# A change to a kernel

A Trainium2 kernel in raw Bass. Each change is traced through the code before it is run; then its result is given, and at the end why.

## The inputs

From the reference program:

~~~python
D_MODEL = 2048
BATCH = 1
SEQ = 256
DEPTH = 1
DEC_BATCH = 8
DEC_SEQ = 8
PAST_LEN = 2048
PAGE_SIZE = 128
N_META = 16
MIX_WIDTH = D_MODEL
GLA_WIDTH = MIX_WIDTH // 2
GLA_HEADS = 4
GLA_DV = GLA_WIDTH // GLA_HEADS
GLA_DK = GLA_DV // 2
GLA_KEY_WIDTH = GLA_HEADS * GLA_DK
GLA_RANK = 16
GLA_GATE_NORM = 16.0
GLA_CHUNK = 64
S5_WIDTH = MIX_WIDTH - GLA_WIDTH
S5_GROUP = 16
S5_GROUPS = S5_WIDTH // S5_GROUP
S5_STATE = 64
N_GROUPS = 4
EXPERTS_PER_GROUP = 8
N_EXPERTS = N_GROUPS * EXPERTS_PER_GROUP
EXPERT_HIDDEN = D_MODEL // 4
TOP_K = 2
EXPERT_BLOCK = 128
EPS = 1e-6
IN_COLS = 2 * GLA_KEY_WIDTH + 2 * GLA_WIDTH + GLA_RANK + S5_WIDTH
kernel_name = 'hymba_gla_s5_hmoe_step'
~~~

The reference program's inputs, by name, type and shape:

~~~text
x_prompt: float32 [1, 256, 2048]
x_sample: float32 [8, 8, 2048]
state_gla: float32 [1, 8, 4, 128, 256]
state_s5_re: float32 [1, 8, 64, 64]
state_s5_im: float32 [1, 8, 64, 64]
meta: float32 [16, 2048]
g_mix: float32 [1, 2048]
w_in: float32 [1, 2048, 4112]
w_gk2: float32 [1, 16, 512]
b_gk: float32 [1, 512]
g_gla: float32 [1, 4, 256]
lam_re: float32 [1, 64, 64]
lam_im: float32 [1, 64, 64]
log_dt: float32 [1, 64]
s5_b_re: float32 [1, 64, 64, 16]
s5_b_im: float32 [1, 64, 64, 16]
s5_c_re: float32 [1, 64, 16, 64]
s5_c_im: float32 [1, 64, 16, 64]
d_skip: float32 [1, 64, 16]
w_glu: float32 [1, 1024, 1024]
b_glu: float32 [1, 1024]
w_out: float32 [1, 2048, 2048]
g_ffn: float32 [1, 2048]
w_rg: float32 [1, 2048, 4]
b_rg: float32 [1, 4]
w_re: float32 [1, 4, 2048, 8]
b_re: float32 [1, 4, 8]
w_gate: float32 [1, 32, 2048, 512]
w_up: float32 [1, 32, 2048, 512]
w_down: float32 [1, 32, 512, 2048]
g_final: float32 [2048]
~~~

## The kernel

This version passes the check below. Parts that the changes do not touch are left out, as marked.

~~~python
import math
from contextlib import ExitStack
import concourse.bass as bass
from concourse import mybir
F32 = mybir.dt.float32
I32 = mybir.dt.int32
U32 = mybir.dt.uint32
BF16 = mybir.dt.bfloat16
ALU = mybir.AluOpType
ACT = mybir.ActivationFunctionType
AX = mybir.AxisListType
D = 2048
# ... lines 13 to 32 left out
SPC = CL // DSEQ
NG, EPG, NE, HID = 4, 8, 32, 512
CAP = 32
EPR = 4
SLOTS = EPR * CAP
NA = 2 * TO
NOVF = (NA - 1) // (CAP + 1)
# ... lines 40 to 42 left out
NOP = (NOVF + EPR - 1) // EPR
# ... lines 44 to 94 left out
def build(nc, A):
    ctx = ExitStack()
    with ctx:
# ... lines 98 to 100 left out
        ps = ctx.enter_context(nc.psum_tensor("ps", [128, 8, 512], F32))
# ... lines 102 to 196 left out
        S = r.take(H, DV)
# ... lines 198 to 250 left out
        ovexp = r.take(EPR * NOP).bitcast(I32)
        novf = r.take(1).bitcast(I32)
# ... lines 253 to 271 left out
        ovcmp = r.take(EPR * NOP, NE)
        ovf = r.take(EPR * NOP)
# ... lines 274 to 364 left out
        rows_named, row_known, rows_loaded = sem("rows_named"), sem("row_known"), sem("rows_loaded")
# ... lines 366 to 374 left out
        sc_done = sem("sc_done")
        sc_added = sem("sc_added")
        last_added = sem("last_added")
        gains_loaded = sem("gains_loaded")
        spread_copied = sem("spread_copied")
        small_done = sem("small_done")
# ... lines 381 to 384 left out
        gains_spread, gfin_ready = sem("gains_spread"), sem("gfin_ready")
# ... lines 386 to 419 left out
        def _(sp):
# ... lines 421 to 424 left out
            def load_chunk(n):
# ... lines 426 to 434 left out
                elif kind == "out":
# ... lines 436 to 489 left out
            def expert_weights(e, first, pieces, fine=False):
                step = 1 if fine else 2
                for j in pieces[::step]:
# ... lines 493 to 497 left out
                    if not fine:
                        used += 2 if j < 8 else 1
                    if first is not None:
                        sp.wait_ge(weights_used, 12 * first + (used - 12))
                    sp.dma_start(arena[:, 2048 * j:2048 * (j + step)],
                                 src[bass.ds(e, 1), :, 2048 * at:2048 * (at + step)].rearrange("e p n -> (e p) n"))\
                        .then_inc(piece_loaded[j], 16)
            sp.wait_ge(st_added, 2 * st_count(NCH))
            sp.dma_start(A["new_gla_prompt"][0, 0].rearrange("h k v -> k h v"), S).then_inc(s_stored, 16)
            for i in range(2):
                sp.dma_start(A["new_gla_sample"][0, SPC * i:SPC * i + SPC].rearrange("s h k v -> k s h v"), sstate[i])\
                    .then_inc(states_stored, 16)
            def store_rows(c):
                cols = slice(256 * c, 256 * c + 256)
                sp.wait_ge(h_added, 3 * c + 2)
                sp.dma_start(hn_rows[0:SEQ, cols].rearrange("(t p) d -> p t d", p=128), hrow[:, 0:2, cols]).then_inc(hn_stored, 16)
                sp.wait_ge(h_added, 3 * c + 3)
                sp.dma_start(hn_rows[SEQ:TO, cols], hrow[0:NS, 2, cols]).then_inc(hn_stored, 16)
            for i in range(2, 8):
                load_chunk(CIDX[("out", i)])
                if i == 2:
                    sp.wait_ge(mix_gla, 2 * (NCH - 1))
                    sp.wait_ge(states_stored, 32)
                if i < 5:
                    expert_weights(0, None, range(4 * i - 8, 4 * i - 4))
                if i == 6:
                    sp.wait_ge(s_stored, 16)
                    sp.wait_ge(hl_copied, 2)
                    sp.wait_ge(wr_ready, 2)
                    sp.wait_ge(piece_loaded[8], 16)
                    sp.wait_ge(piece_loaded[10], 16)
                    down = A["w_down"][0, 1].rearrange("(p k) n -> p (k n)", k=4)
                    sp.dma_start(arena[:, at_d + 6144:at_d + 6144 + 4096], down[:, 0:4096]).then_inc(piece_loaded[8], 16)
                    sp.dma_start(next_down[2], down[:, 4096:6144]).then_inc(piece_loaded[10], 16)
                store_rows(i - 2)
            store_rows(6)
            store_rows(7)
            sp.wait_ge(wout_done, 24)
            sp.dma_start(next_down[3], A["w_down"][0, 1].rearrange("(p k) n -> p (k n)", k=4)[:, 6144:8192])\
                .then_inc(piece_loaded[11], 16)
            sp.wait_ge(piece_loaded[2], 16)
            sp.dma_start(next_first[1], A["w_up"][0, 1].rearrange("(p k) n -> p (k n)", k=KT)[:, 0:2048])\
                .then_inc(piece_loaded[2], 16)
            sp.wait_ge(logits_done, 1)
            sp.wait_ge(h_ss, 24)
            sp.wait_ge(piece_loaded[0], 16)
            sp.dma_start(next_first[0], A["w_gate"][0, 1].rearrange("(p k) n -> p (k n)", k=KT)[:, 0:2048])\
                .then_inc(piece_loaded[0], 16)
            expert_weights(1, 1, [1, 3, 4, 6, 5, 7], True)
            sp.wait_ge(piece_loaded[0], 32)
            sp.wait_ge(piece_loaded[2], 32)
            expert_weights(2, 1, [0, 2], True)
            expert_weights(2, 2, [1, 3], True)
            expert_weights(2, 2, [4, 5, 6, 7])
# ... lines 552 to 561 stand in the diff
                        e = sp.value_load(ovexp[0:1, bass.ds(EPR * o + i, 1)], min_val=0, max_val=NE - 1)
                        expert_weights(e, EPR * o + (NE - EPR + i), range(12))
                sp.nop()
            for i in range(EPR):
                order = [0, 2, 1, 3, 4, 6, 5, 7, 8, 9, 10, 11] if i == EPR - 1 else range(12)
                expert_weights(NE - EPR + i, EPR * n_over + (NE - EPR + i), order, i == EPR - 1)
            outs = [A["y_prompt"][0, 0:128, :], A["y_prompt"][0, 128:256, :], A["y_sample"].rearrange("b t d -> (b t) d")]
            for t in range(3):
                sp.wait_ge(fin_ready, t + 1)
                sp.dma_start(outs[t], hn[0:TR[t], t, :]).then_inc(y_stored, 16)
            sp.wait_ge(y_scattered, 32)
        @block.gpsimd
        def _(pool):
            gp = nc.gpsimd
            st = Steps(pool, pool_steps)
            def keep(ap, pattern, base, mult, count=masks_made):
                st.sync()
                return gp.affine_select(out=ap, in_=ap, compare_op=ALU.is_ge, fill=0.0, base=base,
                                        pattern=pattern, channel_multiplier=mult)
            st(gp.memset(ident, 1.0))
            st(keep(ident, [[-1, 128]], 0, 1))
            st.sync()
            keep(ident, [[1, 128]], 0, -1).then_inc(ident_made, 1)
            def mul(o, a, b):
                st(gp.tensor_tensor(o, a, b, ALU.mult))
            def add(o, a, b):
                st(gp.tensor_tensor(o, a, b, ALU.add))
            def sub(o, a, b):
                st(gp.tensor_tensor(o, a, b, ALU.subtract))
            pool.wait_ge(prm_ready, 1)
            pool.wait_ge(dt_ready, 1)
            mul(pr(X), pr(LR), pr(DT))
            mul(pr(TH), pr(LI), pr(DT))
            mul(pr(T1), pr(LR), pr(LR))
            mul(pr(T2), pr(LI), pr(LI))
            st.sync()
            gp.tensor_tensor(pr(DEN), pr(T1), pr(T2), ALU.add).then_inc(arg_ready, 1)
            st(gp.tensor_scalar(pr(N_), pr(TH), 1.0 / (2 * math.pi), MAGIC, ALU.mult, ALU.add))
            st.sync()
            st(gp.tensor_scalar(pr(N_), pr(N_), -MAGIC, None, ALU.add))
            st.sync()
            st(gp.tensor_scalar(pr(T1), pr(N_), TWO_PI_1, None, ALU.mult))
            st(gp.tensor_scalar(pr(T2), pr(N_), TWO_PI_2, None, ALU.mult))
            st.sync()
            sub(pr(R_), pr(TH), pr(T1))
            st.sync()
            st(gp.tensor_scalar(pr(T1), pr(N_), TWO_PI_3, None, ALU.mult))
            sub(pr(R_), pr(R_), pr(T2))
            st.sync()
            sub(pr(R_), pr(R_), pr(T1))
            st.sync()
            st(gp.tensor_scalar(pr(R_), pr(R_), 3.1415925, -3.1415925, ALU.min, ALU.max))
            st.sync()
            st(gp.tensor_scalar(pr(T1), pr(R_), 0.0, None, ALU.min))
# ... lines 616 to 653 left out
            for m in (qT, kT):
                st(gp.memset(m[:, 0, :, 0:CL if m is qT else PADT], 0.0))
# ... lines 656 to 722 left out
            for lvl, (tab, w) in enumerate([(None, 0), (Bt, 1), (Bt, 2), (At, 1), (At, 2), (At, 4), (At, 8), (At, 16)]):
# ... lines 724 to 726 left out
                if tab is not None:
# ... lines 728 to 811 left out
            pool.wait_ge(row_known, 1)
# ... lines 813 to 818 left out
            for m in range(1, NROUND):
                pool.wait_ge(row_known, m + 1)
# ... lines 821 to 835 left out
        def _(act):
# ... lines 837 to 917 left out
            def evacuate(p):
# ... lines 919 to 928 left out
                elif kind == "a":
                    act.wait_ge(xn_turned, 12)
                    sc.activation(aT, src, ACT.Copy).then_inc(proj_read, 1)
                elif kind in "qkv":
# ... lines 933 to 945 left out
                elif kind == "gk":
# ... lines 947 to 952 left out
                elif kind == "r":
# ... lines 954 to 1026 left out
                act.wait_ge(hl_turned, i + 1)
                sc.activation(hlT[:, 3 * i:3 * i + 3, :], ps[:, 2 + i, 0:384].rearrange("p (a b) -> p a b", b=128),
                              ACT.Copy).then_inc(hl_copied, 1)
            load_table(ACT.Sqrt)
            act.wait_ge(stores, 6 * 16)
            for i in range(8):
                for t in range(3):
                    act.wait_ge(h_added, 3 * i + t + 1)
                    if 3 * i + t:
                        act.wait_ge(h_ss, 3 * i + t)
                    sc.activation(hjunk[0:TR[t]], hrow[0:TR[t], t, 256 * i:256 * i + 256], ACT.Square,
                                  accum_out=ssp[0:TR[t], t, i:i + 1]).then_inc(h_ss, 1)
                for k in range(2):
                    act.wait_ge(hn_turned, 2 * i + k + 1)
                    sc.activation(hT[i % 2][:, k, :], ps[:, 2 + k, 0:TO], ACT.Copy).then_inc(hnT_ready, 1)
            act.wait_ge(logits_done, 1)
            sc.activation(logT[:, 1], ps[64:64 + NL, 7, 0:TO], ACT.Copy).then_inc(logitsT_ready, 1)
            act.wait_ge(h_rstd, 1)
            sc.activation(hss[:, 0:3], hss[:, 0:3], ACT.Sqrt).then_inc(h_rstd, 1)
            def scale_h(t):
                sc.activation(hn[0:TR[t], t, :], hrow[0:TR[t], t, :], ACT.Copy, scale=tok[0:TR[t], t, 1:2])\
                  .then_inc(hn_ready, 1)
            load_table(ACT.Exp)
            for i in range(2):
                act.wait_ge(ex_in, i + 1)
                x_ = (x4.rearrange("p t g -> p (t g)"), x1.rearrange("p t g -> p (t g)"))[i]
                sc.activation(x_, x_, ACT.Exp).then_inc(ex_out, 1)
            def expert(m, i, inputs, last=False):
                n = EPR * m + i
                if isinstance(n, int) and n == 0:
                    act.wait_ge(small_done, 1)
                act.wait_ge(gu_turned, n + 1)
                sc.activation(Hs, gate_up(i)[:, :, 0, :], ACT.Silu).then_inc(silu_ready, 1)
                if last:
                    return
                first = isinstance(m, int) and m == 0
                if first and i == 0:
                    return
                act.wait_ge(weights_used, 12 * (n + 1))
                if not first:
                    act.wait_ge(sc_done, 6 * m)
                for i_ in (0, 1) if first and i == 1 else (i,):
                    for x in range(2):
                        sc.activation(Os[CAP * i_:CAP * i_ + CAP, 512 * x:512 * x + 512],
                                      ps[CAP * x:CAP * x + CAP, 6 + i_ % 2, :], ACT.Copy).then_inc(out_a, 1)
            def copy_gains(quarters):
                for x in quarters:
                    act.wait_ge(gains_spread, x + 1)
                    sc.activation(gfin[:, 512 * x:512 * x + 512], ps[:, 2 + x % 2, :], ACT.Copy).then_inc(gfin_ready, 1)
            load_table(ACT.Silu)
            expert(0, 0, 0)
            expert(0, 1, None)
            act.wait_ge(h_rstd, 3)
            for t in range(3):
# ... lines 1081 to 1092 stand in the diff
                    for i in range(1, EPR):
                        expert(o + (NROUND - 1), i, None)
                act.nop()
            def token_root(t):
                act.wait_ge(last_added, 2 * (t + 1))
                sc.activation(hn[0:TR[t], t, :], hrow[0:TR[t], t, :], ACT.Square, accum_out=ssum[0:TR[t], 8 + t:9 + t])\
                  .then_inc(fin_rstd[t], 1)
                act.wait_ge(fin_ss[t], 1)
                sc.activation(ssum[0:TR[t], 8 + t:9 + t], ssum[0:TR[t], 8 + t:9 + t], ACT.Sqrt).then_inc(fin_rstd[t], 1)
            m_last = n_over + (NROUND - 1)
            expert(m_last, 0, m_last)
            expert(m_last, 1, None)
            copy_gains((0, 1))
            expert(m_last, 2, None)
            copy_gains((2, 3))
            load_table(ACT.Sqrt)
            for t in range(3):
                token_root(t)
            load_table(ACT.Silu)
            act.wait_ge(hsel_done, 1)
            sc.activation(hsel, ps[:, 6, :], ACT.Copy).then_inc(hsel_copied, 1)
            expert(m_last, 3, None, True)
            load_table(ACT.Sqrt)
            act.wait_ge(yq_ready, 1)
            act.wait_ge(sc_done, 6 * m_last + 6)
            sc.activation(Os[:, 0:512], yq, ACT.Square, accum_out=ssq[:, 0:1]).then_inc(yq_ss, 1)
            act.wait_ge(yq_root, 1)
            sc.activation(ssq[:, 1:2], ssq[:, 1:2], ACT.Sqrt).then_inc(yq_root, 1)
        @block.vector
        def _(dve):
            ve = nc.vector
            st = Steps(dve, dve_steps)
            def mean(t):
                v = xss[0:XT_ROWS, t:t + 1]
                dve.wait_ge(xn_sq, t + 1)
                ve.tensor_scalar(v, v, 1.0 / D, EPS, ALU.mult, ALU.add).then_inc(xn_rstd, 1)
            def inverse(t):
                dve.wait_ge(xn_sqrt, t + 1)
                ve.reciprocal(rstd_x[0:XT_ROWS, t, :], bc(xss[0:XT_ROWS, t:t + 1], 1, 128)).then_inc(xn_rstd, 1)
            def part(n):
                t, g = n // 4, n % 4
                dve.wait_ge(xn_turned, n + 1)
                ve.tensor_tensor(xnT[:, 4 * g:4 * g + 4, XT_ROWS * t:XT_ROWS * t + XT_ROWS],
                                 ps[:, XB[n % 4], 0:4 * XT_ROWS].rearrange("p (k t) -> p k t", k=4),
                                 bc(gmix[:, 4 * g:4 * g + 4].unsqueeze(2), 2, XT_ROWS), ALU.mult).then_inc(xn_ready, 1)
            def normalise(g):
                if g < 3:
                    dve.wait_ge(raw_read, g + 1)
                else:
                    dve.wait_ge(proj_done, 1)
                x = xnT[:, 4 * g:4 * g + 4, :]
                ve.tensor_tensor(x, x, bc(rstd_row.unsqueeze(1), 1, 4), ALU.mult).then_inc(xn_ready, 1)
            dve.wait_ge(ldt_loaded, 16)
            ve.tensor_copy(ldt_x, bc(ldt_ld.unsqueeze(2), 2, P)).then_inc(ldt_spread, 1)
# ... lines 1147 to 1371 left out
            def add_states(c, which=None):
                sample = c >= NCP
                for s_ in which or range(SPC if sample else 1):
                    dve.wait_ge(st_done, st_count(c) + (4 * (s_ // 2) + 3 + s_ % 2 if sample else 2))
                    for h_ in range(H):
                        b_, at = state_bank(c, s_, h_)
# ... lines 1378 to 1386 left out
                        ve.scalar_tensor_tensor(out=dst, in0=dst, scalar=dcol, in1=ps[:, b_, at:at + DV], op0=ALU.mult,
# ... lines 1388 to 1515 left out
            ve.tensor_scalar(rowid, ps[:, 1, 0:1], -1.0, float(NO_ROW), ALU.mult, ALU.add).then_inc(row_known, 1)
# ... lines 1517 to 1519 left out
            st(ve.tensor_tensor(ov, ovc, ov, ALU.subtract))
            st.sync()
            for t in range(3):
                st(ve.tensor_tensor(Mx[:, t], M[:, t], bc(ov.unsqueeze(1), 1, 2), ALU.mult))
            st.sync()
            st(ve.tensor_reduce(u2[1], Mx, AX.X, ALU.add))
            st.sync()
            st(ve.tensor_tensor(u2[1], u2[1], eid, ALU.subtract))
            st.sync()
            st(ve.tensor_scalar(u2[1], u2[1], float(NE - 1), float(CAP), ALU.add, ALU.mult))
            st.sync()
            st(ve.tensor_tensor(u2[1], u2[1], u2[2], ALU.mult))
            st.sync()
            st(ve.tensor_tensor(u2[3], u2[3], u2[1], ALU.add))
            st.sync()
            st(ve.tensor_copy(destf, u2[3]))
            st.sync()
            st(ve.tensor_tensor(ovcmp[0:1], bc(ovc[0:1, :].unsqueeze(1), 1, EPR * NOP),
                                bc(iota32[0:1, 0:EPR * NOP].unsqueeze(2), 2, NE), ALU.is_le))
            st.sync()
            st(ve.tensor_reduce(ovf[0:1], ovcmp[0:1], AX.X, ALU.add))
            st(ve.tensor_scalar(ov[0:1, 0:1], ovc[0:1, NE - 1:NE], 0.0, float(NOP), ALU.is_gt, ALU.mult))
            st.sync()
            st(ve.tensor_scalar(ovf[0:1], ovf[0:1], float(NE - 1), None, ALU.min))
            st.sync()
            st(ve.tensor_copy(ovexp[0:1], ovf[0:1]))
            st(ve.tensor_copy(novf[0:1], ov[0:1, 0:1]))
            st.sync()
            dve.sem_inc(small_done, 1)
            def to_diagonals():
                for t in range(3):
                    for k in range(4):
                        src = (destf, ewt)[k // 2][0:TR[t], t, k % 2:k % 2 + 1]
                        ve.tensor_scalar(diag[0:TR[t], t, k, 0:TR[t]], ident[0:TR[t], 0:TR[t]], src, None, ALU.mult)\
                            .then_inc(diag_ready, 1)
            def spread_copies():
                for i, dst in enumerate((slotB, ewtB)):
                    dve.wait_ge(spread_done, i + 1)
                    ve.tensor_copy(dst, ps[:, 4 + 2 * i:6 + 2 * i, 0:TO]).then_inc(spread_copied, 1)
            def way_back(m, column=slotp):
                if isinstance(m, int) and m == 0:
                    dve.wait_ge(spread_copied, 2)
                elif column is not slotp:
                    dve.wait_ge(wsel_ready, m)
                    dve.wait_ge(sc_done, 6 * m)
                else:
                    dve.wait_ge(whalf, m)
                    ve.tensor_scalar(slotp, slotp, float(SLOTS), None, ALU.add).then_inc(wstep, 1)
                    dve.wait_ge(wstep, m)
                    dve.wait_ge(wsel_ready, m)
                    dve.wait_ge(sc_done, 6 * m)
                ve.scalar_tensor_tensor(out=Wh, in0=slotB, scalar=column, in1=ewtB, op0=ALU.is_equal, op1=ALU.mult)\
                    .then_inc(whalf, 1)
                dve.wait_ge(whalf, m + 1)
# ... lines 1574 to 1580 stand in the diff
                    .then_inc(last_added if last else sc_added, 1)
            def expert(m, i, inputs, ahead=None, sel=None, column=slotp):
                n, first = EPR * m + i, isinstance(m, int) and m == 0
                back, start, late = i == 0 and not first, first and not i, first and i == 1
                if i == 0 and inputs is not None:
                    x_parts(inputs, xT if first else xT2)
# ... lines 1587 to 1606 stand in the diff
                elif back:
                    way_back(m, column)
                elif sel is not None and not start:
                    select(sel)
                if start:
                    return
                dve.wait_ge(weights_used, 12 * (n + 1))
                if not first:
                    dve.wait_ge(sc_done, 6 * m)
                for i_ in (0, 1) if late else (i,):
                    for x in range(2, 4):
                        ve.tensor_copy(Os[CAP * i_:CAP * i_ + CAP, 512 * x:512 * x + 512],
                                       ps[CAP * x:CAP * x + CAP, 6 + i_ % 2, :]).then_inc(out_b, 1)
                if late:
                    spread_copies()
                    name_row(ahead)
                    way_back(m, column)
            def name_row(m):
                dve.wait_ge(rows_named, m + 1)
                ve.tensor_scalar(row_scale, ident, ps[:, 3, 1:2], None, ALU.mult)
                ve.tensor_scalar(rowid, ps[:, 3, 0:1], -1.0, float(NO_ROW), ALU.mult, ALU.add).then_inc(row_known, 1)
            def scale_rows(i):
                x = xrow0.rearrange("p (c k) -> p c k", k=KT)[:, :, 4 * i:4 * i + 4]
                ve.tensor_scalar(x, x, ps[:, 1, 1:2], None, ALU.mult).then_inc(rows_scaled, 1)
            def x_parts(m, to=xT):
                first = isinstance(m, int) and m == 0
                if first:
                    dve.wait_ge(rows_loaded, 16)
                    scale_rows(0)
                    scale_rows(1)
                for i in range(4):
                    if first and 1 <= i < 3:
                        scale_rows(i + 1)
                    dve.wait_ge(x_turned, 4 * m + i + 1)
                    ve.tensor_tensor(to[:, 4 * i:4 * i + 4], ps[:, 2 + i % 2, :].rearrange("p (k t) -> p k t", k=4),
                                     bc(gT[:, 4 * i:4 * i + 4].unsqueeze(2), 2, SLOTS), ALU.mult)\
                      .then_inc((xT_a, xT_b)[i % 2], 1)
            def select(m):
                dve.wait_ge(p_ready, 3 * m)
                ve.tensor_scalar(slot, slot, float(SLOTS), None, ALU.add).then_inc(p_step, 1)
                dve.wait_ge(p_step, m)
                for t in range(3):
                    ve.tensor_scalar(Psel[:, t], slot, destf[:, t, 0:1], None, ALU.is_equal).then_inc(p_half, 1)
                dve.wait_ge(p_half, 3 * m + 3)
                for t in range(3):
                    ve.scalar_tensor_tensor(out=Psel[:, t], in0=slot, scalar=destf[:, t, 1:2], in1=Psel[:, t],
                                            op0=ALU.is_equal, op1=ALU.add).then_inc(p_ready, 1)
            expert(0, 0, 0, None, 1)
            expert(0, 1, None, 1)
# ... lines 1656 to 1661 stand in the diff
                expert(m, 2, None)
                expert(m, 3, m + 1, None, m + 2)
# ... lines 1664 to 1670 stand in the diff
                    for i in range(1, EPR):
                        expert(o + (NROUND - 1), i, None)
                dve.nop()
            def last_norm(t):
                rr = slice(0, TR[t])
                x_ = ssum[rr, 8 + t:9 + t]
                dve.wait_ge(fin_rstd[t], 1)
                ve.tensor_scalar(x_, x_, 1.0 / D, EPS, ALU.mult, ALU.add).then_inc(fin_ss[t], 1)
                dve.wait_ge(fin_rstd[t], 2)
                ve.reciprocal(ssum[rr, 12 + t:13 + t], x_).then_inc(fin_ss[t], 1)
                dve.wait_ge(fin_ss[t], 2)
                ve.scalar_tensor_tensor(out=hn[rr, t, :], in0=hrow[rr, t, :], scalar=ssum[rr, 12 + t:13 + t],
                                        in1=gfin[rr], op0=ALU.mult, op1=ALU.mult).then_inc(fin_ready, 1)
            m_last = n_over + (NROUND - 1)
            dve.wait_ge(rconst, 2)
            expert(m_last, 0, None, None, None, slotq)
            dve.wait_ge(wsel_ready, m_last + 1)
            ve.tensor_reduce(wrow, Wsel, AX.X, ALU.add).then_inc(wrow_ready, 1)
            expert(m_last, 1, None)
            dve.wait_ge(p_ready, 3 * (m_last + 2))
            for t in range(3):
                ve.tensor_scalar(Psel[:, t], slotL, destf[:, t, 0:1], None, ALU.is_equal).then_inc(p_half, 1)
            dve.wait_ge(p_half, 3 * (m_last + 3))
            for t in range(3):
                ve.scalar_tensor_tensor(out=Psel[:, t], in0=slotL, scalar=destf[:, t, 1:2], in1=Psel[:, t],
                                        op0=ALU.is_equal, op1=ALU.add).then_inc(p_ready, 1)
            expert(m_last, 2, None)
            n = EPR * m_last + (EPR - 1)
            add_part(m_last, 0, True)
            add_part(m_last, 1, True)
            add_part(m_last, 2, True)
            dve.wait_ge(gfin_ready, 4)
            last_norm(0)
            add_part(m_last, 3, True)
            add_part(m_last, 4, True)
            last_norm(1)
            add_part(m_last, 5, True)
            dve.wait_ge(rows_named, NROUND + 1)
            ve.tensor_copy(wq, ps[:, 1, 1:2]).then_inc(wq_ready, 1)
            ve.tensor_scalar(rowf, ps[:, 1, 0:1], -4.0, 4.0 * NO_ROW, ALU.mult, ALU.add).then_inc(rowf_ready, 1)
            dve.wait_ge(rowf_ready, 1)
            ve.tensor_tensor(rowf, rowf, xcol, ALU.add).then_inc(rowf_ready, 1)
            dve.wait_ge(rowf_ready, 2)
            ve.tensor_copy(row_p, rowf).then_inc(rows_ready, 1)
            ve.tensor_scalar(rowc, rowf, 4.0 * SEQ, 4.0 * NO_ROW, ALU.is_lt, ALU.mult).then_inc(rowf_ready, 1)
            dve.wait_ge(rowf_ready, 3)
            ve.tensor_tensor(rowc, rowc, rowf, ALU.add).then_inc(rowf_ready, 1)
            dve.wait_ge(rowf_ready, 4)
            ve.tensor_scalar(row_s, rowc, -4.0 * SEQ, None, ALU.add).then_inc(rows_ready, 1)
            last_norm(2)
            dve.wait_ge(weights_used, 12 * n + 8)
            ve.tensor_copy(GUs, ps[:, 0, :]).then_inc(gu_copied, 1)
            dve.wait_ge(silu_ready, n + 1)
            ve.tensor_tensor(HT, Hs, gate_up(EPR - 1)[:, :, 1, :], ALU.mult)\
# ... lines 1725 to 1740 left out
        def _(pe):
# ... lines 1742 to 1846 left out
            def gla_back(c):
# ... lines 1848 to 1858 left out
                if c:
                    te.matmul(ps[:, 6, 0:DV], PTm[c % 2], Vn[c % 2], start=True, stop=False, skip_group_check=True)
                    for s_ in range(SPC if sample else 1):
                        for h_ in range(H):
# ... lines 1863 to 1865 left out
                            last = s_ == (SPC if sample else 1) - 1
                            mm = te.matmul(ps[rows, 6, 0:DV], lhs, rhs, start=False, stop=last, skip_group_check=True)
# ... lines 1868 to 1873 left out
            def states(c, s_, heads):
                for h_ in heads:
                    rows = slice(CL * h_, CL * h_ + CL)
                    b_, at = state_bank(c, s_, h_)
                    mm = te.matmul(ps[:, b_, at:at + DV], Kexp[rows, s_, :], Vn[c % 2][rows], start=True, stop=True)
# ... lines 1879 to 1897 left out
            for p, (kind, i) in enumerate(TILES):
# ... lines 1899 to 1906 left out
                if n is not None and n >= 1 and i % 2 == 0:
# ... lines 1908 to 1915 left out
                for k in range(kt):
# ... lines 1917 to 1931 left out
                    elif kind == "gk":
# ... lines 1933 to 1983 left out
            for i in range(8):
# ... lines 1985 to 1987 left out
                for t in range(3):
                    if t == 2 and i:
                        pe.wait_ge(h_added, 3 * i)
                    elif i >= 2:
# ... lines 1992 to 2024 left out
            def gather(m):
                pe.wait_ge(p_ready, 3 * (m + 1))
                pe.wait_ge(hn_ready, 3)
                pe.wait_ge(xT_a, 2 * m)
                pe.wait_ge(xT_b, 2 * m)
                for i in range(4):
                    if i == 2:
                        pe.wait_ge(xT_a, 2 * m + 1)
                    if i == 3:
                        pe.wait_ge(xT_b, 2 * m + 1)
                    for k in range(4):
                        for t in range(3):
                            mm = te.matmul(ps[:, 2 + i % 2, SLOTS * k:SLOTS * (k + 1)], hn[0:TR[t], t, 4 * i + k:D:KT],
                                           Psel[0:TR[t], t, :], start=(t == 0), stop=(t == 2))
                    mm.then_inc(x_turned, 1)
            def name_first_rows():
                for t in range(3):
                    pe.wait_ge(p_ready, t + 1)
                    mm = te.matmul(ps[:, 1, 0:2], Psel[0:TR[t], t, :], tok[0:TR[t], t, :], start=(t == 0), stop=(t == 2))
                mm.then_inc(rows_named, 1)
                pe.wait_ge(row_known, 1)
                stay_busy(6)
            def name_rows(m):
                pe.wait_ge(p_ready, 3 * (m + 1))
                for t in range(3):
                    mm = te.matmul(ps[:, 3, 0:2], Psel[0:TR[t], t, :], tok[0:TR[t], t, :], start=(t == 0), stop=(t == 2))
                mm.then_inc(rows_named, 1)
            def turn_rows(m, quarters=range(4)):
                first = isinstance(m, int) and m == 0
                if not first:
                    pe.wait_ge(rows_loaded, 16 * (m + 1))
                for i in quarters:
                    if first:
                        pe.wait_ge(rows_scaled, i + 1)
                    if i == 2:
                        pe.wait_ge(xT_a, 2 * m + 1)
                    if i == 3:
                        pe.wait_ge(xT_b, 2 * m + 1)
                    for k in range(4):
                        out = ps[:, 2 + i % 2, SLOTS * k:SLOTS * (k + 1)]
                        if first:
                            mm = te.transpose(out, xrow0[:, 4 * i + k:D:KT], ident)
                        else:
                            mm = te.matmul(out, xrow[:, 4 * i + k:D:KT], row_scale, start=True, stop=True)
                    mm.then_inc(x_turned, 1)
            def spread():
                pe.wait_ge(diag_ready, 12)
                for k in range(4):
                    if k >= 2:
                        pe.wait_ge(out_a, 2 * k - 2)
                        pe.wait_ge(out_b, 2 * k - 2)
                    for t in range(3):
                        mm = te.matmul(ps[:, 4 + k, 128 * t:128 * t + TR[t]], ones[0:TR[t], :],
                                       diag[0:TR[t], t, k, 0:TR[t]], start=True, stop=True)
                    if k % 2:
# ... lines 2080 to 2086 stand in the diff
                        pe.wait_ge(sc_added, 6 * m)
                    done = EPR - 1 if last else EPR
# ... lines 2089 to 2098 stand in the diff
                mm.then_inc(sc_done, 1)
            def take_rows(m):
                pe.wait_ge(p_ready, 3 * (m + 3))
                for t in range(3):
                    te.matmul(ps[:, 1, 0:1], Psel[0:TR[t], t, :], tok[0:TR[t], t, 0:1], start=(t == 0), stop=(t == 2))
                pe.wait_ge(wrow_ready, 1)
                pe.wait_ge(rconst, 2)
                te.matmul(ps[:, 1, 1:2], fold[SLOTS - CAP:SLOTS, :], wrow[SLOTS - CAP:SLOTS], start=True, stop=True)\
                  .then_inc(rows_named, 1)
                pe.wait_ge(last_added, 6)
                for t in range(3):
                    for x in range(4):
                        mm = te.matmul(ps[CAP * x:CAP * x + CAP, 6, :], Psel[0:TR[t], t, CAP * x:CAP * x + CAP],
                                       hrow[0:TR[t], t, 512 * x:512 * x + 512], start=(t == 0), stop=(t == 2))
                mm.then_inc(hsel_done, 1)
            def spread_gains(quarters):
                pe.wait_ge(gains_loaded, 7 * 16)
                for x in quarters:
                    if x >= 2:
                        pe.wait_ge(gfin_ready, x - 1)
                    te.matmul(ps[:, 2 + x % 2, :], ones[CAP * x:CAP * x + 1, :], gfinX[CAP * x:CAP * x + 1, :],
                              start=True, stop=True).then_inc(gains_spread, 1)
            def expert(m, i, inputs, ahead=None, turned=None, over=False, ending=False):
                n, first = EPR * m + i, isinstance(m, int) and m == 0
                rows, xt = m if turned is None else turned, xT2 if over else xT
                back = i == 0 and not first
                start = first and not i
                late = first and i == 1
                last = ending and i == EPR - 1
                if start:
                    name_first_rows()
                    turn_rows(0, range(2))
                else:
                    if over and i == 0:
                        gather(rows)
                    pe.wait_ge(xT_a, 2 * rows + 2)
                    pe.wait_ge(xT_b, 2 * rows + 2)
                if last:
                    pe.wait_ge(gfin_ready, 4)
                    for x in range(4):
                        add_back(m, x, True)
                for q in range(4):
                    if start:
                        pe.wait_ge((xT_a, xT_b)[q % 2], q // 2 + 1)
                    if last and q == 3:
                        take_rows(m)
                    if q % 2 == 0:
                        pe.wait_ge(piece_loaded[2 * q], 16 * (n + 1))
                        pe.wait_ge(piece_loaded[2 * q + 2], 16 * (n + 1))
                    elif last or late or (first and i == 2 and q == 1):
                        loads = (3 if q == 1 else 2) if last else n
                        pe.wait_ge(piece_loaded[2 * q - 1], 16 * loads)
                        pe.wait_ge(piece_loaded[2 * q + 1], 16 * loads)
                    for k in range(2):
                        for x in range(4):
                            up, at = x // 2, 2 * k + x % 2
                            mm = te.matmul(ps[CAP * x:CAP * x + CAP, 0, :], xt[:, 4 * q + at, CAP * i:CAP * i + CAP],
                                           (next_first[up] if late and q == 0 else wpiece[4 * (q // 2) + 2 * up + q % 2])
                                           [:, HID * at:HID * at + HID],
# ... lines 2158 to 2177 stand in the diff
                for k in range(4):
                    at = 256 * (i % 2) + 2 * CAP * k
                    mm = te.matmul(ps[:, 1, at:at + 2 * CAP], GUs[:, k:HID:4], fold2.rearrange("p x t -> p (x t)"),
# ... lines 2181 to 2186 stand in the diff
                    pe.wait_ge(spread_copied, 2)
                if not first or i >= 2:
                    pe.wait_ge(out_a, 2 * (n - 1))
                    pe.wait_ge(out_b, 2 * (n - 1))
                for k in range(4):
                    if k % 2 == 0:
                        pe.wait_ge(piece_loaded[8 + k], 16 * (n + 1))
                    elif last or (late and k == 3):
                        pe.wait_ge(piece_loaded[8 + k], 32 if last and k == 3 else 16)
                    for x in range(4):
                        mm = te.matmul(ps[CAP * x:CAP * x + CAP, 6 + i % 2, :], HT[:, k, :],
                                       (next_down[k] if late else wpiece[8 + k])[:, 512 * x:512 * x + 512],
                                       start=(k == 0), stop=(k == 3))
                    mm.then_inc(weights_used, 1)
                if late:
                    spread()
                    name_rows(ahead)
            expert(0, 0, 0)
# ... lines 2205 to 2217 stand in the diff
                        expert(o + (NROUND - 1), i, None, None, o + NROUND, True)
                pe.nop()
            for i in range(EPR):
                expert(n_over + (NROUND - 1), i, None, None, NROUND - 1, False, True)
            pe.wait_ge(yq_ss, 1)
            te.matmul(ps[:, 1, 2:3], fold, ssq[:, 0:1], start=True, stop=True).then_inc(yq_folded, 1)
_INS = ["x_prompt", "x_sample", "state_gla", "state_s5_re", "state_s5_im", "meta", "g_mix", "w_in", "w_gk2", "b_gk",
        "g_gla", "lam_re", "lam_im", "log_dt", "s5_b_re", "s5_b_im", "s5_c_re", "s5_c_im", "d_skip", "w_glu", "b_glu",
        "w_out", "g_ffn", "w_rg", "b_rg", "w_re", "b_re", "w_gate", "w_up", "w_down", "g_final"]
_OUTS = {"y_prompt": (1, 256, 2048), "y_sample": (8, 8, 2048), "new_gla_prompt": (1, 1, 4, 128, 256),
         "new_s5_re_prompt": (1, 1, 64, 64), "new_s5_im_prompt": (1, 1, 64, 64), "new_gla_sample": (1, 8, 4, 128, 256),
         "new_s5_re_sample": (1, 8, 64, 64), "new_s5_im_sample": (1, 8, 64, 64)}
def kernel(**inputs):
    import numpy as _np
    import concourse.bacc as _bacc
    from concourse import mybir as _mybir
    from concourse.bass_utils import run_bass_kernel_spmd as _run
    nc = _bacc.Bacc("TRN2", target_bir_lowering=False, num_devices=1)
    arrays, args = {}, {}
    for name in _INS:
        a = _np.ascontiguousarray(inputs[name])
        arrays[f"in_{name}"] = a
        args[name] = nc.dram_tensor(f"in_{name}", a.shape, _mybir.dt.from_np(a.dtype), kind="ExternalInput").ap()
    for name, shape in _OUTS.items():
        args[name] = nc.dram_tensor(f"out_{name}", shape, _mybir.dt.float32, kind="ExternalOutput").ap()
    build(nc, args)
    r = _run(nc, [arrays], core_ids=[0])
    return tuple(r.results[0][f"out_{name}"] for name in _OUTS)
~~~

## The check

Each version is built for the chip and then run in the instruction-level simulator with its race detector on. The run must end, and the outputs must be finite and agree with the reference within bounds. A version can fail by a data race, a semaphore race, a deadlock, NaN or inf, wrong values, a read of memory that it has not written, or a refusal by the build. The simulator fills memory that was never written with NaN and refuses most reads of bytes that still belong to an earlier tile.

## Change 1, to the kernel above

~~~diff
--- before.py
+++ after.py
@@ -552,10 +552,10 @@
             sp.wait_ge(piece_loaded[8], 32)
             sp.wait_ge(piece_loaded[10], 32)
             expert_weights(2, 1, [8, 9, 10, 11])
+            sp.wait_ge(small_done, 1)
+            n_over = sp.value_load(novf[0:1, 0:1], min_val=0, max_val=NOP)
             with sp.Fori(3, NE - EPR) as e:
                 expert_weights(e, e, range(12))
-            sp.wait_ge(small_done, 1)
-            n_over = sp.value_load(novf[0:1, 0:1], min_val=0, max_val=NOP)
             with sp.If(n_over > 0):
                 with sp.Fori(0, NOP) as o:
                     for i in range(EPR):
@@ -1081,12 +1081,12 @@
                 scale_h(t)
             expert(0, 2, None)
             expert(0, 3, 1)
+            n_over = act.value_load(novf[0:1, 0:1], min_val=0, max_val=NOP)
             with act.Fori(1, NROUND - 1) as m:
                 expert(m, 0, None)
                 expert(m, 1, None)
                 expert(m, 2, None)
                 expert(m, 3, m + 1)
-            n_over = act.value_load(novf[0:1, 0:1], min_val=0, max_val=NOP)
             with act.If(n_over > 0):
                 with act.Fori(0, NOP) as o:
                     expert(o + (NROUND - 1), 0, o + (NROUND - 1))
@@ -1574,7 +1574,7 @@
                 ve.tensor_tensor(Wsel, Wh[:, 0], Wh[:, 1], ALU.add).then_inc(wsel_ready, 1)
             def add_part(m, i, last=False):
                 t, j = i // 2, i % 2
-                b_ = 2 if last and j else 4
+                b_ = 4 - 2 * j
                 dve.wait_ge(sc_done, 6 * m + i + 1)
                 d_ = hrow[0:TR[t], t, 1024 * j:1024 * j + 1024]
                 ve.tensor_tensor(d_, d_, ps[0:TR[t], b_:b_ + 2, :].rearrange("p b c -> p (b c)"), ALU.add)\
@@ -1587,20 +1587,24 @@
                     if sel is not None and not start:
                         select(sel)
                 if back:
-                    for x in range(5):
-                        add_part(m - 1, x)
+                    if ahead is not None:
+                        name_row(ahead)
+                    add_part(m - 1, 0)
+                    add_part(m - 1, 1)
                 dve.wait_ge(weights_used, 12 * n + 8)
                 ve.tensor_copy(GUs, ps[:, 0, :]).then_inc(gu_copied, 1)
                 if start:
                     select(sel)
-                elif ahead is not None and not late:
-                    name_row(ahead)
+                if back:
+                    add_part(m - 1, 2)
+                    add_part(m - 1, 3)
                 if i and inputs is not None:
                     x_parts(inputs)
                 dve.wait_ge(silu_ready, n + 1)
                 ve.tensor_tensor(HT, Hs, gate_up(i)[:, :, 1, :], ALU.mult)\
                     .then_inc(hid_ready, 1)
                 if back:
+                    add_part(m - 1, 4)
                     add_part(m - 1, 5)
                 if late:
                     to_diagonals()
@@ -1656,6 +1660,7 @@
             expert(0, 2, None)
             expert(0, 3, 1, None, 2)
             dve.wait_ge(hn_ready, 3)
+            n_over = dve.value_load(novf[0:1, 0:1], min_val=0, max_val=NOP)
             with dve.Fori(1, NROUND - 1) as m:
                 expert(m, 0, None, m + 1)
                 expert(m, 1, None)
@@ -1664,7 +1669,6 @@
             dve.wait_ge(whalf, NROUND - 1)
             st(ve.tensor_scalar(slotp, slotp, float(SLOTS), None, ALU.add))
             st.sync()
-            n_over = dve.value_load(novf[0:1, 0:1], min_val=0, max_val=NOP)
             with dve.If(n_over > 0):
                 with dve.Fori(0, NOP) as o:
                     expert(o + (NROUND - 1), 0, o + NROUND, None, o + (NROUND + 1))
@@ -2080,7 +2084,7 @@
                         mm.then_inc(spread_done, 1)
             def add_back(m, i, last=False):
                 t, j = i // 2, i % 2
-                b_ = 2 if last and i % 2 else 4
+                b_ = 4 - 2 * j
                 rows = slice(0, SLOTS - CAP if last else SLOTS)
                 if i == 0:
                     if last:
@@ -2089,10 +2093,8 @@
                     pe.wait_ge(out_a, 2 * EPR * m + 2 * done)
                     pe.wait_ge(out_b, 2 * EPR * m + 2 * done)
                     pe.wait_ge(wsel_ready, m + 1)
-                elif not last:
-                    pe.wait_ge(sc_added, 6 * m + i)
                 elif i >= 2:
-                    pe.wait_ge(last_added, i - 1)
+                    pe.wait_ge(last_added if last else sc_added, i - 1 if last else 6 * m + i - 1)
                 for x in range(2):
                     mm = te.matmul(ps[0:TR[t], b_ + x, :], Wsel[rows, 128 * t:128 * t + TR[t]],
                                    Os[rows, 1024 * j + 512 * x:1024 * j + 512 * x + 512], start=True, stop=True)
@@ -2158,20 +2160,25 @@
                                            start=(q == 0 and k == 0), stop=(q == 3 and k == 1))
                         if k == 1:
                             mm.then_inc(weights_used, 2)
-                        if back and q in (1, 2):
-                            add_back(m - 1, 2 * (q - 1) + k)
                         if last and q < 2 and k == 1:
                             add_back(m, 4 + q, True)
                     if start and q < 2:
                         turn_rows(0, range(2 + q, 3 + q))
+                    if back and q == 1:
+                        if ahead is not None:
+                            name_rows(ahead)
+                        add_back(m - 1, 0)
+                        if ahead is not None:
+                            pe.wait_ge(row_known, ahead + 1)
+                        add_back(m - 1, 1)
                     if ending and i in (1, 2) and q == 1:
+                        pe.wait_ge(sc_added, 6 * m)
                         spread_gains((2 * i - 2, 2 * i - 1))
                 if back:
-                    add_back(m - 1, 4)
+                    add_back(m - 1, 2)
+                    add_back(m - 1, 3)
                 elif i and inputs is not None:
                     turn_rows(inputs)
-                if ahead is not None and not late:
-                    name_rows(ahead)
                 pe.wait_ge(gu_copied, n + 1)
                 if start:
                     pe.wait_ge(rconst, 2)
@@ -2181,6 +2188,7 @@
                                    start=True, stop=True)
                 mm.then_inc(gu_turned, 1)
                 if back:
+                    add_back(m - 1, 4)
                     add_back(m - 1, 5)
                 pe.wait_ge(hid_ready, n + 1)
                 if first and i == 2:
@@ -2205,13 +2213,13 @@
             expert(0, 1, None, 1)
             expert(0, 2, None)
             expert(0, 3, 1)
+            pe.wait_ge(small_done, 1)
+            n_over = pe.value_load(novf[0:1, 0:1], min_val=0, max_val=NOP)
             with pe.Fori(1, NROUND - 1) as m:
                 expert(m, 0, None, m + 1)
                 expert(m, 1, None)
                 expert(m, 2, None)
                 expert(m, 3, m + 1)
-            pe.wait_ge(small_done, 1)
-            n_over = pe.value_load(novf[0:1, 0:1], min_val=0, max_val=NOP)
             with pe.If(n_over > 0):
                 with pe.Fori(0, NOP) as o:
                     for i in range(EPR):
~~~

### Trace

1. The diff in order.
   - SP: the `small_done` wait and the `novf` load move ahead of the `Fori(3, NE - EPR)` loop.
   - ACT: the `novf` load moves ahead of its round loop.
   - DVE `add_part`: `b_ = 4 - 2 * j`, so odd parts read banks 2-3 in every round.
   - DVE `expert`: `name_row` comes first in a back expert; parts 0,1 precede the GUs copy, 2,3 follow it, and 4,5 follow HT.
   - DVE: the `novf` load moves up.
   - PE `add_back`: same bank rule; for i >= 2 it waits on `sc_added` at `6*m + i - 1`.
   - PE `expert`: at q == 1, `name_rows`, back 0, a `row_known` wait, back 1; then 2,3 after the q loop and 4,5 after `gu_turned`. `spread_gains` gets a wait `sc_added >= 6*m`.
   - PE: the `small_done` wait and load move up.

2. Are the moved loads covered? DVE writes `novf[0:1]`, runs `st.sync()`, then `dve.sem_inc(small_done, 1)`. SP and PE carry their wait along with the load. ACT's load has no adjacent wait, but `expert(0, 0, 0)` ran `act.wait_ge(small_done, 1)` for n == 0. DVE has synced its own write. Can SP block? It has already passed loads gated by `weights_used`, such as `expert_weights(2, 1, [8, 9, 10, 11])`. That first gate needs expert work which DVE performs after `small_done`. There is no cycle. The value stays live across one more loop, as it already did across the overflow loop. These loads are covered.

3. Bank reuse within one round, m = 1 (n = 4), adding round 0. Back 0 writes banks 4-5, back 1 writes 2-3. Back 2 (4-5) waits `sc_added >= 1`, so part 0 is read. Back 3 (2-3) waits for 2, covering part 1. Back 4 waits for 3, covering part 2; back 5 waits for 4, covering part 3. For a middle round m = 3 the base is 12 and the values are 13, 14, 15, 16. Each is exactly the last reader of the same bank pair. The PSUM page of the Trainium skill makes a simultaneous TensorE write and VectorE read of one bank and quadrant an error; each write here waits for that read, and parts in progress sit in the other pair.

4. What was in banks 4-5 before back 0, which has no `sc_added` wait? For m = 1, `spread()` filled banks 4-7, and `pe.wait_ge(spread_copied, 2)` in expert (0,2) covers their reading. For later m the last reader is part 4 of the earlier round. DVE runs it in expert (m-1,0), ahead of its GUs copy of expert (m-1,1), and PE waited for that `gu_copied`. The VectorE queue is strict FIFO by the skill's PSUM page, and the increment sits on a later instruction of that queue. Closed.

5. What was in banks 2-3 before `name_rows` and back 1? `turn_rows(m)` in expert (m-1,3) wrote them and `x_parts` read them. PE begins expert (m,0) with `xT_a` and `xT_b` at `2 * rows + 2`, which are attached to the last reads of each bank. `name_rows(m+1)` then writes bank 3 columns 0:2. DVE reads them twice in `name_row`, the second read raising `row_known` to m + 2. PE waits `ahead + 1` = m + 2 before back 1. At m = 1 this is 3: one from the first rows, one from `name_row(1)`, one from `name_row(2)`. Matched.

6. The other direction: can `turn_rows(m+1)` in expert (m,3) overwrite banks 2-3 while part 5 of round m-1 is unread? It lacks an `sc_added` wait. DVE queues part 5 in expert (m,0), before the GUs copies for n+1 and n+2. PE passed those two `gu_copied` waits in experts 1 and 2 before reaching `turn_rows`. The same fact covers the overflow `gather`, which starts in the next round.

7. Deadlock check on expert (m,0).
   - DVE waits `rows_named`; PE raises it at q == 1 after `p_ready >= 3 * (m + 2)`. For m = 1 that is 9: the first selection gives 3, `select(1)` 6, `select(2)` in expert (0,3) 9.
   - Back 0 needs all Os copies of the previous round and `wsel_ready`, all queued before this expert on ACT and DVE.
   - DVE takes parts 0,1, then waits `12n + 8`. PE finishes q = 3 with no DVE need beyond `row_known`.
   - Back 2,3 need parts 0,1, already ahead of the GUs copy. DVE copies GUs, then takes 2,3; PE passes `gu_copied`, raises `gu_turned`, then issues back 4 and 5, whose needs are parts 2 and 3.
   - ACT gives Silu, DVE makes HT, then takes 4,5. PE waits `hid_ready` after issuing back 5. Nothing circles.

8. Are row buffers rewritten too early, now that `name_row` runs before the GUs copy? `row_scale` is last read by `turn_rows(m)`, queued ahead of `name_rows(m+1)` whose completion raises `rows_named`; matmuls complete in order. `turn_rows(m)` also waited `rows_loaded` at `16 * (m + 1)`, so the gather using the old `rowid` and filling `xrow` has ended. Some of Pool's waits are left out, but nothing printed makes its new release unsafe.

9. Overflow and ending rounds. PE passes ahead None for overflow, DVE passes `o + NROUND, None`, so neither names rows. In overflow, `gather` fills banks 2-3 and PE waits both xT semaphores before back 1. In the ending round both sides have ahead None. Total `rows_named` before `take_rows` is NROUND, so DVE's final wait for NROUND + 1 still fits.

10. `spread_gains` writes banks 2 and 3 in ending expert 1, q == 1. Part 5 of the prior round may be reading those banks, which makes this a real new hazard. The added `pe.wait_ge(sc_added, 6 * m)` requires parts 0-5 of all m earlier rounds. DVE reaches part 5 inside ending expert 0, where PE has already issued back 5, so it cannot hang. The final `add_back` keeps its old banks, waits `gfin_ready >= 4` first, and its `last_added` values i - 1 are unchanged.

11. Os and Wsel: ACT and DVE still wait `sc_done >= 6 * m` before rewriting Os, and `way_back` waits the same count. The add order per hrow element is unchanged across rounds, so the values hold. No operand is new in kind: DVE reads one PSUM input and one SBUF input.

12. Forecast: no fault found. The riskiest new access is back 1 overwriting bank 3 after `name_rows`; `pe.wait_ge(row_known, ahead + 1)` closes it. Next is `spread_gains`, closed by its `sc_added` wait. A residual risk lies in the hidden Pool lines and in registers held longer.

Verdict before the run: it passes the check (chance of passing: 88 in 100).

### Result

The version passed the check. It also gave the right result on a Trainium2 chip.

## Why change 1 passed

A near version failed with a data race:

~~~text
PsumBankConflict: PSUM bank conflict (core 0): PE WRITE(ps) and the earlier DVE READ(ps) both use PSUM bank 2, partitions 0-31, and nothing orders them: the earlier instruction is DVE instruction #957 and engine PE is only synchronized with DVE instructions through #955.
Prior Instruction I-3565 : DVE TensorTensor wait:S[sc_done]>=R[DVE_tmp_3562] out=[dt.float32@arena_set+43008:[[53188, 64], [1, 1024]]] in=[dt.float32@arena_set+43008:[[53188, 64], [1, 1024]], dt.float32@ps_set+1024:[[4096, 64], [1, 1024]]] op=AluOpType.add  update:S[sc_added]++1
[cut]
~~~

From that version to this one:

~~~diff
--- before.py
+++ after.py
@@ -2173,4 +2173,5 @@
                         add_back(m - 1, 1)
                     if ending and i in (1, 2) and q == 1:
+                        pe.wait_ge(sc_added, 6 * m)
                         spread_gains((2 * i - 2, 2 * i - 1))
                 if back:
~~~

Odd parts now use banks 2-3 in every round (`b_ = 4 - 2 * j`), and `spread_gains` writes those banks in the ending round. DVE reads part 5 of the preceding round last in ending expert 0, after HT. PE reaches `spread_gains((0, 1))` at q == 1 of ending expert 1, before that expert's `gu_copied` wait. Its latest sync with DVE's work there is `hid_ready`, raised by HT.

The near version lacked `pe.wait_ge(sc_added, 6 * m)` and failed there. The message's read starts at `ps_set+1024`, which is bank 2 at 512 elements a bank. It spans 64 partitions and 1024 elements and raises `sc_added`: part 5, with t = 2, j = 1. PE was synchronized only through #955, the read being #957. That fits HT, part 4, part 5. The PE instruction is not named; likely it is the x = 0 matmul of `spread_gains`.

The added wait needs all six parts of each of the m earlier rounds, so part 5 has been read. DVE can finish it, since PE issued back 5 in expert 0.

The deciding rule, one bank and quadrant not used by two unordered engines, comes from the message and the Trainium skill's PSUM page. Inside a round, `6 * m + i - 1` and the `row_known` wait hold the banks; removing either was not run.

The trace in hindsight. The forecast was right. Step 10 decided it: it found part 5 against `spread_gains` and the added wait, which the near version's message confirms. Recounts hold: `sc_added` thresholds 13 to 16 at m = 3, `row_known` 3 and `p_ready` 9 at m = 1, NROUND `rows_named` before `take_rows`. Step 12 ranked the `row_known` wait above this one, but named both. Step 8 rested partly on left-out Pool lines, and step 12 left registers open; the pass in the simulator and the right result on the chip settle both for this version.

To carry over. When a change moves a PSUM read to other banks, list every later writer of those banks, including ones outside the loop such as the ending round's. For each, check that a wait the writer has already passed covers the last queued read, not just an earlier instruction on the reader's queue.
